# A change to a kernel

A Trainium2 kernel in Tile for eight cores. Each change is traced through the code before it is run; then its result is given, and at the end why.

## The inputs

From the reference program:

~~~python
D_MODEL = 1024
BATCH = 1
SEQ = 256
DEPTH = 2
N_A = DEPTH // 2
N_B = DEPTH - N_A
N_DENSE = (DEPTH + 1) // 2
N_MOE = DEPTH // 2
CONV_WIDTH = 3
HEAD_DIM = 64
N_HEADS = D_MODEL // (2 * HEAD_DIM)
V_DIM = 2 * HEAD_DIM
D_FF = 256 * ((8 * D_MODEL // 3 + 255) // 256)
N_EXPERTS = 8
TOP_K = 2
D_FF_EXPERT = 7 * D_MODEL // 2
Q_BLOCK = 128
EPS = 1e-6
kernel_name = "yoco_shortconv_diffattn_moe"
_drawn_inputs = setup_float32
def setup_float32(seed: int = 0) -> dict:
    key = jax.random.key(0)
    ks = jax.random.split(key, 24)
    D = D_MODEL
    f32 = jnp.float32
    def nrm(k, shape, scale):
        return jax.random.normal(k, shape, f32) * scale
    def gain(k, shape):
        return 1.0 + 0.02 * jax.random.normal(k, shape, f32)
    kv_width = 2 * N_HEADS * HEAD_DIM + N_HEADS * V_DIM
    return {
        "x": jax.random.normal(ks[0], (BATCH, SEQ, D), f32),
        "ln_mix": gain(ks[1], (DEPTH, D)),
        "ln_ffn": gain(ks[2], (DEPTH, D)),
        "conv_w_in": nrm(ks[3], (N_A, D, 3 * D), D ** -0.5),
        "conv_w": nrm(ks[4], (N_A, CONV_WIDTH, D), CONV_WIDTH ** -0.5),
        "conv_w_out": nrm(ks[5], (N_A, D, D), D ** -0.5),
        "ln_kv": gain(ks[6], (D,)),
        "w_kv": nrm(ks[7], (D, kv_width), D ** -0.5),
        "k_norm": gain(ks[8], (HEAD_DIM,)),
        "attn_w_q": nrm(ks[9], (N_B, D, 2 * N_HEADS * HEAD_DIM), D ** -0.5),
        "q_norm": gain(ks[10], (N_B, HEAD_DIM)),
        "lam_params": nrm(ks[11], (N_B, 4, HEAD_DIM), 0.1),
        "sub_norm": gain(ks[12], (N_B, V_DIM)),
        "attn_w_o": nrm(ks[13], (N_B, N_HEADS * V_DIM, D), (N_HEADS * V_DIM) ** -0.5),
        "ffn_w_gu": nrm(ks[14], (N_DENSE, D, 2 * D_FF), D ** -0.5),
        "ffn_w_down": nrm(ks[15], (N_DENSE, D_FF, D), D_FF ** -0.5),
        "router_w": nrm(ks[16], (N_MOE, D, N_EXPERTS), D ** -0.5),
        "moe_w_gu": nrm(ks[17], (N_MOE, N_EXPERTS, D, 2 * D_FF_EXPERT), D ** -0.5),
        "moe_w_down": nrm(ks[18], (N_MOE, N_EXPERTS, D_FF_EXPERT, D), D_FF_EXPERT ** -0.5),
    }
def setup_float32(seed=0):
    import zlib
    import numpy as np
    out = dict(_drawn_inputs(seed))
    spreads = {}
    factors = {'ln_kv': 2.851, 'k_norm': 4.676, 'q_norm': 2.86, 'sub_norm': 3.72}
    for name, (base, spread) in spreads.items():
        noise = np.random.default_rng([zlib.crc32(name.encode()), seed]).standard_normal(out[name].shape)
        drawn = base * np.exp(spread * noise) if base else spread * noise
        out[name] = __import__('jax').numpy.asarray(drawn.astype(out[name].dtype))
    for name, factor in factors.items():
        out[name] = (out[name] * factor).astype(out[name].dtype)
    return out
def setup_inputs():
    return {k: jnp.asarray(v).astype(jnp.bfloat16) for k, v in setup_float32(0).items()}
~~~

## The kernel

This version passes the check below. Parts that the changes do not touch are left out, as marked.

~~~python
import math
import concourse.bass as bass
from concourse import mybir
C8 = ("core_a", "core_b", "hbm")
BF = mybir.dt.bfloat16
F16 = mybir.dt.float16
F32 = mybir.dt.float32
I32 = mybir.dt.int32
AF = mybir.ActivationFunctionType
OP = mybir.AluOpType
AX = mybir.AxisListType
RG = [list(range(8))]
EPS = 1e-6
LAM_INIT = 0.8 - 0.6 * math.exp(-0.3)
OUTSTANDING = 4
def input_shard_spec():
    return {
        "conv_w": (None, None, C8),
        "conv_w_out": (None, None, C8),
        "attn_w_q": (None, None, C8),
        "attn_w_o": (None, None, C8),
        "ffn_w_down": (None, C8, None),
        "router_w": (None, C8, None),
        "moe_w_gu": (None, C8, None, None),
        "moe_w_down": (None, C8, None, None),
    }
def kernel(tc, ins, outs):
    nc = tc.nc
    V, S, G, T, SP = nc.vector, nc.scalar, nc.gpsimd, nc.tensor, nc.sync
    pid_sp = SP.partition_id()
    pid_v = V.partition_id()
    with (
        tc.sbuf_pool(name="big", bufs=1) as big,
        tc.sbuf_pool(name="const", bufs=1) as cp,
        tc.sbuf_pool(name="work", bufs=1) as wk,
    ):
        CH = 8 * 2 * 256 * 2
        DN0 = 14 * CH
        class Region:
            def __init__(self, lo, hi):
                self.p, self.hi = lo, hi
            def __call__(self, shape, dt, name):
                n = mybir.dt.size(dt)
                for d in shape[1:]:
                    n *= d
                t = big.tile(list(shape), dt, name=name, offset=self.p)
                self.p += (n + 31) // 32 * 32
                assert self.p <= self.hi, (name, self.p, self.hi)
                return t
        wgu = [None] * 14
        D = Region(DN0, DN0 + 57344)
        E = Region(9 * CH, 14 * CH)
        w_in = D([128, 8, 3, 128], BF, "w_in")
        w_out = D([128, 8, 128], BF, "w_out")
        w_fgu = D([128, 8, 2, 352], BF, "w_fgu")
        w_fdn = D([128, 3, 1024], BF, "w_fdn")
        w_kv = D([128, 8, 2, 128], BF, "w_kv")
        w_q = D([128, 8, 128], BF, "w_q")
# ... lines 59 to 63 left out
        B = Region(DN0, DN0 + 31 * 1024)
# ... lines 65 to 69 left out
        x3m = wk.tile([128, 8, 2, 74], F32, name="x3m")
        x3a = x3m[:, :, :, 0:64].bitcast(F16)
        NS = mybir.DependencyInfo(mybir.DependencyClass.NoSync, mybir.DependencyReason.DATA)
        def behind(a, b, why="order"):
            tc.add_manual_dep(a.ins, b.ins.name, NS, reason=why)
        fence = [None, []]
        def actf(out, in_, func, **kw):
            i = S.activation(out, in_, func, **kw)
            if fence[0] is not None:
                behind(i, fence[0], "table")
            fence[1].append(i)
            return i
        def table(name):
            p = S.preload_act_table_set(name)
            for i in fence[1]:
                behind(p, i, "table")
            fence[0], fence[1] = p, []
        table("natural_log_exp_and_others")
        g0 = cp.tile([16, 128], BF, name="g0")
        g2 = cp.tile([3, 128], BF, name="g2")
        xr = ins["x"][0].rearrange("(t p) d -> p t d", p=128)
        for t in range(2):
            (SP if t == 0 else S).dma_start(out=x_sb[:, t, :], in_=xr[:, t, :])
            if t == 0:
                S.dma_start(out=g0[:], in_=ins["ln_mix"].rearrange("a (r p) -> (a r) p", p=128))
        zw = cp.tile([128, 512], BF, name="zw")
        V.memset(zw[:], 0.0)
        idf = cp.tile([128, 128], F32, name="idf")
        V.memset(idf[:], 0.0)
        G.affine_select(out=idf[:], in_=idf[:], compare_op=OP.not_equal, fill=1.0, base=0, pattern=[[-1, 128]], channel_multiplier=1)
        idb = cp.tile([128, 128], BF, name="idb")
        V.tensor_copy(out=idb[:], in_=idf[:])
        g1 = cp.tile([27, 128], BF, name="g1")
        G.dma_start(out=g2[:], in_=ins["conv_w"][0])
        G.dma_start(out=g1[0:16, :], in_=ins["ln_ffn"].rearrange("a (r p) -> (a r) p", p=128))
        G.dma_start(out=g1[16:24, :], in_=ins["ln_kv"].rearrange("(r p) -> r p", p=128))
        G.dma_start(out=g1[24:25, :], in_=ins["sub_norm"][:, :])
        kq = ins["k_norm"].rearrange("(a d) -> a d", a=1)
        G.dma_start(out=g1[25:26, :].rearrange("a (b d) -> a b d", b=2), in_=kq.unsqueeze(1).broadcast_to([1, 2, 64]))
        G.dma_start(out=g1[26:27, :].rearrange("a (b d) -> a b d", b=2), in_=ins["q_norm"][:, :].unsqueeze(1).broadcast_to([1, 2, 64]))
        w_r = cp.tile([128, 8], BF, name="w_r")
        G.dma_start(out=w_r[:], in_=ins["router_w"][0])
        lp = cp.tile([1, 4, 64], BF, name="lp")
        G.dma_start(out=lp[:], in_=ins["lam_params"][:, :, :])
        xo = cp.tile([128, 2, 128], BF, name="xo")
        own = bass.ds(pid_sp * 128, 128)
        last = []
        def wload(out, in_):
            d = SP.dma_start(out=out, in_=in_)
            if len(last) >= OUTSTANDING:
                tc.add_manual_dep(
                    d.ins, last[-OUTSTANDING].ins.name,
                    mybir.DependencyInfo(mybir.DependencyClass.Sync, mybir.DependencyReason.DATA),
                    reason="pace",
                )
            last.append(d)
            return d
        cin = ins["conv_w_in"][0].rearrange("(k p) (j f) -> p k j f", p=128, j=3)
        def halves(out, in_):
            for h in range(2):
                wload(out[:, h * 4:h * 4 + 4], in_[:, h * 4:h * 4 + 4])
        for j in (0, 1, 2):
            wload(w_in[:, :, j, :], cin[:, :, j, own])
        halves(w_out[:], ins["conv_w_out"][0].rearrange("(k p) f -> p k f", p=128))
        fgu = ins["ffn_w_gu"][0].rearrange("(k p) (j f) -> p k j f", p=128, j=2)
        for kk in range(2):
            for j in range(2):
                wload(w_fgu[:, kk * 4:kk * 4 + 4, j, :], fgu[:, kk * 4:kk * 4 + 4, j, bass.ds(pid_sp * 352, 352)])
        fdn = ins["ffn_w_down"][0]
        for i in range(2):
            wload(w_fdn[:, i, :], fdn[i * 128:i * 128 + 128])
        wload(w_fdn[0:96, 2, :], fdn[256:352])
        kv = ins["w_kv"].rearrange("(k p) (j f) -> p k j f", p=128, j=2)
        halves(w_kv[:, :, 0], kv[:, :, 0, own])
        halves(w_q[:], ins["attn_w_q"][0].rearrange("(k p) f -> p k f", p=128))
        halves(w_kv[:, :, 1], kv[:, :, 1, own])
        halves(w_o[:], ins["attn_w_o"][0].rearrange("(k p) f -> p k f", p=128))
        mgu = ins["moe_w_gu"][0, 0].rearrange("(k p) f -> p k f", p=128)
        def load_chunk(c):
            wgu[c] = big.tile([128, 8, 2, 256], BF, name=f"wgu{c}", offset=c * CH)
            for j in range(2):
                for kk in range(2):
                    wload(wgu[c][:, kk * 4:kk * 4 + 4, j, :], mgu[:, kk * 4:kk * 4 + 4, j * 3584 + c * 256:j * 3584 + c * 256 + 256])
        for c in range(9):
            load_chunk(c)
        mdn = ins["moe_w_down"][0, 0].rearrange("(k p) f -> p k f", p=128)
        def const(shape, dt, name):
            return cp.tile(shape, dt, name=name)
        eps = const([128, 1], F32, "eps")
        V.memset(eps[:], EPS)
        eps2 = const([128, 1], F32, "eps2")
        V.memset(eps2[:], EPS * EPS)
        idh = const([128, 128], F16, "idh")
        V.tensor_copy(out=idh[:], in_=idf[:])
        onef = const([128, 128], F32, "onef")
        V.memset(onef[:], 1.0)
        ones = const([128, 128], BF, "ones")
        V.memset(ones[:], 1.0)
        idh8 = const([128, 128], F16, "idh8")
        V.tensor_scalar(out=idh8[:], in0=idf[:], scalar1=0.125, scalar2=None, op0=OP.mult)
        zero = const([128, 1], F32, "zero")
        V.memset(zero[:], 0.0)
        epso = const([128, 128], BF, "epso")
        V.memset(epso[:], 128.0 * EPS)
        bones = const([128, 128], BF, "bones")
        V.memset(bones[:], 0.0)
        V.memset(bones[0:64, 0:64], 256.0)
        V.memset(bones[64:128, 64:128], 256.0)
        maskb = const([128, 128], BF, "maskb")
        G.memset(maskb[:], 0.0)
        G.affine_select(out=maskb[:], in_=maskb[:], compare_op=OP.is_ge, fill=-1e30, base=0, pattern=[[-1, 128]], channel_multiplier=1)
        tri = const([128, 128], BF, "tri")
        G.memset(tri[:], 0.0)
        G.affine_select(out=tri[:], in_=tri[:], compare_op=OP.is_ge, fill=1.0, base=0, pattern=[[-1, 128]], channel_multiplier=1)
        iota = const([128, 256], F16, "iota")
        G.iota(iota[:], pattern=[[1, 256]], base=1, channel_multiplier=0, allow_small_or_imprecise_dtypes=True)
        own8 = const([128, 8], F32, "own8")
        V.memset(own8[:], 0.0)
        V.memset(own8[:, bass.ds(pid_v, 1)], 1.0)
        hE = wk.tile([128, 8, 256], BF, name="hE")
        act = [wk.tile([128, 256], BF, name=f"act{m}") for m in range(2)] + [None] * 26
        def rsqrt_from(out, ss, scale, bias=None):
            actf(out, ss, AF.Ln, bias=(eps if bias is None else bias)[:], scale=scale)
            actf(out, out, AF.Exp, scale=-0.5)
        with (
            tc.psum_pool(name="ups", bufs=1) as pp,
            tc.collective(replica_groups=RG, shared_outs=[bza[:], x1a[:], dra[:], x2a[:], oa[:], x3m[:]], sems=6) as cc,
        ):
            nx = [0]
            def send(dst, src, repeat=None, rearrange=None):
                sem = cc.sems[nx[0]]
                nx[0] += 1
                if rearrange:
                    inc = cc.remote_dma_broadcast_einops(dst, src, remote_sem=sem, rearrange=rearrange)
                else:
                    inc = cc.remote_dma_broadcast_einops(dst, src, remote_sem=sem, repeat=repeat or "R p f -> S p R f")
                cc.wait_inc(sem, inc, acquire=[dst])
            def ps(tag="mm", bufs=5, shape=(128, 512), dt=F32):
                return pp.tile(list(shape), dt, name="ps_" + tag, tag=tag, bufs=bufs)
            pw = pp.tile([128, 512], F32, name="pw", bufs=1)
            def warm(n, after=None):
                for _ in range(n):
                    i = T.matmul(pw[:], lhsT=zw[:, 0:128], rhs=zw[:], start=True, stop=True)
                    if after is not None:
                        behind(i, after, "warm")
                return i
            def warm_on(n, rhs):
                for _ in range(n):
                    T.matmul(pw[:, 0:256], lhsT=zw[:, 0:128], rhs=rhs, start=True, stop=True)
            w0 = warm(7)
            tg = ps("tp", 2, (128, 1024), BF)
            behind(T.transpose(tg[:, 0:16], g0[:], idb[0:16, 0:16]), w0)
            gA = const([128, 16], F32, "gA")
            V.tensor_copy(out=gA[:], in_=tg[:, 0:16])
            ss0 = wk.tile([128, 2], F32, name="ss0")
            r0 = wk.tile([128, 2], F32, name="r0")
            for t in range(2):
                actf(junk[:], x_sb[:, t, :], AF.Square, accum_out=ss0[:, t:t + 1])
            for kk in range(4):
                tp = ps("tp", 2, (128, 1024), BF)
                for i in range(2):
                    for t in range(2):
                        i_ = T.transpose(tp[:, i * 256 + t * 128:i * 256 + t * 128 + 128], x_sb[:, t, (kk * 2 + i) * 128:(kk * 2 + i) * 128 + 128], idb[:])
                        behind(i_, w0)
                for i in range(2):
                    k = kk * 2 + i
                    hT = V.tensor_scalar(out=h0T[:, k, :], in0=tp[:, i * 256:i * 256 + 256], scalar1=gA[:, k:k + 1], scalar2=None, op0=OP.mult)
                    if k == 5:
                        h5 = hT
            rsqrt_from(r0[:], ss0[:], 1.0 / 1024)
            dg = E([128, 2, 128], F32, "dg")
            pR0 = ps()
            for t in range(2):
                behind(V.tensor_scalar(out=dg[:, t, :], in0=idf[:], scalar1=r0[:, t:t + 1], scalar2=None, op0=OP.mult), h5)
                T.matmul(pR0[:, t * 128:t * 128 + 128], lhsT=onef[:], rhs=dg[:, t, :], start=True, stop=True)
            R0 = E([128, 256], F32, "R0")
            R0q = E([128, 256], F32, "R0q")
            actf(R0q[:], pR0[:, 0:256], AF.Square)
            actf(R0[:], pR0[:, 0:256], AF.Copy)
            tg = ps("tp", 2, (128, 1024), BF)
            T.transpose(tg[:, 0:3], g2[:], idb[0:3, 0:3])
            gC = const([128, 3], F32, "gC")
            V.tensor_copy(out=gC[:], in_=tg[:, 0:3])
            def mm8(out, w, rhs):
                for k in range(8):
                    i = T.matmul(out, lhsT=w(k), rhs=rhs(k), start=(k == 0), stop=(k == 7))
                return i
            pc, pv, pb = ps(), ps(), ps()
            for j, pt in ((0, pb), (1, pc), (2, pv)):
                i = mm8(pt[:, 0:256], lambda k: w_in[:, k, j, :], lambda k: h0T[:, k, :])
            warm(6, i)
            bR = E([128, 256], F32, "bR")
# ... lines 262 to 268 left out
            V.tensor_scalar(out=z[:], in0=up[:, 0:256], scalar1=gC[:, 0:1], scalar2=None, op0=OP.mult)
            V.scalar_tensor_tensor(out=z[:], in0=up[:, 1:257], scalar=gC[:, 1:2], in1=z[:], op0=OP.mult, op1=OP.add)
            V.scalar_tensor_tensor(out=z[:], in0=up[:, 2:258], scalar=gC[:, 2:3], in1=z[:], op0=OP.mult, op1=OP.add)
            bz = E([128, 256], F16, "bz")
            bzi = V.tensor_tensor(out=bz[:], in0=z[:], in1=bR[:], op=OP.mult)
            warm_on(10, bz[:])
            send(bza[:], bz[:])
            tg = ps("tp", 2, (128, 1024), BF)
            T.transpose(tg[:, 0:27], g1[:], idb[0:27, 0:27])
            gB = const([128, 27], F32, "gB")
            V.tensor_copy(out=gB[:], in_=tg[:, 0:27])
            xT = wk.tile([128, 256], F32, name="xT")
            behind(V.tensor_copy(out=xo[:], in_=x_sb[:, :, bass.ds(pid_v * 128, 128)]), bzi)
            tp = ps("tp", 2, (128, 1024), BF)
            for t in range(2):
                T.transpose(tp[:, t * 128:t * 128 + 128], xo[:, t, :], idb[:])
            actf(xT[:], tp[:, 0:256], AF.Copy)
            fgs = E([128, 8, 2, 352], F16, "fgs")
# ... lines 287 to 293 left out
            x1 = wk.tile([128, 256], F32, name="x1")
# ... lines 295 to 297 left out
            sqi = [None]
            def squares(xa, name, reg):
                sq = reg([128, 8, 256], BF, "sq" + name)
                for q in range(4):
                    a = xa[:, 2 * q:2 * q + 2, :]
                    if q % 2 == 0:
                        actf(sq[:, 2 * q:2 * q + 2, :], a, AF.Square)
                    else:
                        sqi[0] = V.tensor_tensor(out=sq[:, 2 * q:2 * q + 2, :], in0=a, in1=a, op=OP.mult)
                return sq
# ... lines 308 to 324 left out
            gq = wk.tile([128, 2], F32, name="gq")
# ... lines 326 to 328 left out
            gown = wk.tile([128, 1], F32, name="gown")
            gsel = wk.tile([128, 8], F32, name="gsel")
            behind(V.tensor_tensor(out=gsel[:], in0=gB[:, 8:16], in1=own8[:], op=OP.mult), sqi[0])
            V.tensor_reduce(out=gown[:], in_=gsel[:], axis=AX.X, op=OP.add)
            w_rg = wk.tile([128, 8], F16, name="w_rg")
# ... lines 334 to 361 left out
            lt = wk.tile([1, 2, 64], F32, name="lt")
            lti = V.tensor_tensor(out=lt[:], in0=lp[:, 0::2, :], in1=lp[:, 1::2, :], op=OP.mult)
            lsum = wk.tile([1, 2], F32, name="lsum")
            V.tensor_reduce(out=lsum[:], in_=lt[:], axis=AX.X, op=OP.add)
            actf(lsum[:], lsum[:], AF.Exp)
            nl1 = wk.tile([1, 1], F32, name="nl1")
# ... lines 368 to 374 left out
            x2m = wk.tile([128, 256], F16, name="x2m")
            V.tensor_tensor(out=x2m[:], in0=px2[:, 0:256], in1=x1[:], op=OP.add)
            x2 = wk.tile([128, 256], F32, name="x2")
# ... lines 378 to 380 left out
            nlam = wk.tile([128, 1], F32, name="nlam")
            T.matmul(px2[:, 256:257], lhsT=onef[0:1, :], rhs=nl1[:], start=True, stop=True)
            V.tensor_copy(out=nlam[:], in_=px2[:, 256:257])
            x2t = wk.tile([128, 2, 128], F32, name="x2t")
            tp = ps("tp", 2, (128, 512), F32)
# ... lines 386 to 401 left out
            ssq2 = wk.tile([128, 2], F32, name="ssq2")
# ... lines 403 to 417 left out
            rq = wk.tile([128, 2, 2], F32, name="rq")
# ... lines 419 to 421 left out
            rt2 = wk.tile([128, 2], F32, name="rt2")
# ... lines 423 to 429 left out
            for qb in (1, 0):
                nk = 128 * (qb + 1)
                pss = [ps(), ps()]
                nmx = wk.tile([128, 2], F32, name="nmx", tag="nmx", bufs=2)
                ssm = wk.tile([128, 2], F32, name="ssm", tag="ssm", bufs=2)
                pe = B([128, 2, 256], F32, f"pe{qb}")
                for c in range(2):
# ... lines 437 to 439 left out
                    V.tensor_tensor(out=nmx[:, c:c + 1], in0=nmx[:, c:c + 1], in1=rq[:, qb, c:c + 1], op=OP.mult)
                    actf(pe[:, c, 0:nk], pss[c][:, 0:nk], AF.Exp, bias=nmx[:, c:c + 1], scale=rq[:, qb, c:c + 1], accum_out=ssm[:, c:c + 1])
                if qb == 1:
                    for t in range(2):
                        V.tensor_scalar(out=vsb[:, t, :], in0=pvv[:, t * 128:t * 128 + 128], scalar1=rt2[:, t:t + 1], scalar2=None, op0=OP.mult)
                rc = wk.tile([128, 2], F32, name="rc", tag="rc", bufs=2)
                V.reciprocal(rc[:, 0:1], ssm[:, 1:2])
                V.scalar_tensor_tensor(out=rc[:, 1:2], in0=ssm[:, 0:1], scalar=nlam[:], in1=rc[:, 0:1], op0=OP.mult, op1=OP.mult)
                asb = B([128, 256], F16, f"asb{qb}")
                V.scalar_tensor_tensor(out=asb[:, 0:nk], in0=pe[:, 1, 0:nk], scalar=rc[:, 1:2], in1=pe[:, 0, 0:nk], op0=OP.mult, op1=OP.add)
                tp = ps("tp", 2, (128, 1024), F16)
                for kb in range(qb + 1):
                    T.transpose(tp[:, kb * 128:kb * 128 + 128], asb[:, kb * 128:kb * 128 + 128], idh[:])
                ai = V.tensor_copy(out=aT[:, 0:qb + 1, qb * 128:qb * 128 + 128], in_=tp[:, 0:nk].rearrange("p (a f) -> p a f", a=qb + 1))
                dgi = V.tensor_scalar(out=dgo[:, qb, :], in0=idf[:], scalar1=ssm[:, 0:1], scalar2=ssm[:, 0:1], op0=OP.mult, op1=OP.mult)
                if qb == 1:
                    d1 = dgi
            behind(d1, ai)
            behind(dgi, ai)
            po = ps()
            T.matmul(po[:, 0:256], lhsT=vsb[:, 0, :], rhs=aT[:, 0, :], start=True, stop=True)
            T.matmul(po[:, 128:256], lhsT=vsb[:, 1, :], rhs=aT[:, 1, 128:256], start=False, stop=True, skip_group_check=True)
            osq = B([128, 256], BF, "osq")
            actf(osq[:], po[:, 0:256], AF.Square)
            pos_ = ps()
            T.matmul(pos_[:, 0:256], lhsT=ones[:], rhs=osq[:], start=True, stop=True)
            for t in range(2):
                i = T.matmul(pos_[:, t * 128:t * 128 + 128], lhsT=epso[:], rhs=dgo[:, t, :], start=False, stop=True, skip_group_check=True)
            warm(6, i)
            Ro = B([128, 256], F32, "Ro")
# ... lines 470 to 476 left out
            x3c = B([128, 256], F16, "x3c")
            V.tensor_tensor(out=x3c[:], in0=px3[:, 0:256], in1=x2[:], op=OP.add)
            x3s = B([128, 256], BF, "x3s")
            V.tensor_tensor(out=x3s[:], in0=x3c[:], in1=x3c[:], op=OP.mult)
# ... lines 481 to 487 left out
            for t in range(2):
                T.matmul(pl[:, t * 16:t * 16 + 8], lhsT=x3c[:, t * 128:(t + 1) * 128], rhs=w_rg[:], start=True, stop=True)
                i = T.matmul(pl[:, t * 16 + 8:t * 16 + 9], lhsT=x3s[:, t * 128:(t + 1) * 128], rhs=ones[:, 0:1], start=True, stop=True)
            V.tensor_tensor(out=x3t[:, :, 0:64].bitcast(F16), in0=pt3[:, 0:256].rearrange("p (t f) -> p t f", t=2), in1=x2t[:], op=OP.add)
            actf(x3f[:, :, 0:9], pl[:, 0:32].rearrange("p (t f) -> p t f", t=2)[:, :, 0:9], AF.Copy)
            send(x3m[:], x3t[:], "R p t f -> S p R t f")
        with tc.psum_pool(name="mps", bufs=1) as mp:
            GB = [mp.tile([128, 512], F32, name=f"gb{i}") for i in range(4)]
            for _ in range(3):
                for i in range(4):
                    T.matmul(GB[i][:], lhsT=zw[:, 0:128], rhs=zw[:], start=True, stop=True)
            for i in range(6):
                T.matmul(GB[i % 4][:], lhsT=zw[:, 0:128], rhs=x3a[:, 0:2, :, :], start=True, stop=True)
            def ps(tag="m", bufs=2, shape=(128, 512), dt=F32):
                return mp.tile(list(shape), dt, name="mp_" + tag, tag=tag, bufs=bufs)
            lg = wk.tile([128, 2, 10], F32, name="lg")
            V.tensor_reduce(out=lg[:], in_=x3m[:, :, :, 64:74].rearrange("p r t f -> p t f r"), axis=AX.X, op=OP.add)
            r3 = wk.tile([128, 2], F32, name="r3")
            rsqrt_from(r3[:], lg[:, :, 8], 1.0 / 1024)
            table("silu_and_others")
            x3n = B([128, 2, 8, 128], BF, "x3n")
            top = wk.tile([128, 2, 8], F32, name="top")
            lo = wk.tile([128, 2], F32, name="lo")
            lsel = wk.tile([128, 2, 8], F32, name="lsel")
            for t in range(2):
                V.max(out=top[:, t, :], in_=lg[:, t, 0:8])
            V.tensor_tensor(out=lsel[:], in0=lg[:, :, 0:8], in1=own8[:].unsqueeze(1).broadcast_to([128, 2, 8]), op=OP.mult)
            V.tensor_reduce(out=lo[:], in_=lsel[:], axis=AX.X, op=OP.add)
            mk = wk.tile([128, 2], BF, name="mk")
            mki = V.tensor_tensor(out=mk[:], in0=lo[:], in1=top[:, :, 1], op=OP.is_ge)
            for t in range(2):
                behind(V.tensor_scalar(out=x3n[:, t], in0=x3a[:, :, t, :], scalar1=r3[:, t:t + 1], scalar2=None, op0=OP.mult), mki)
            pp_ = ps("pq", 1)
            T.matmul(pp_[:, 2:3], lhsT=ones[:], rhs=mk[:, 0:1], start=True, stop=False)
            T.matmul(pp_[:, 2:3], lhsT=ones[:], rhs=mk[:, 1:2], start=False, stop=True)
            T.matmul(pp_[:, 0:1], lhsT=tri[:], rhs=mk[:, 0:1], start=True, stop=True)
            T.matmul(pp_[:, 1:2], lhsT=tri[:], rhs=mk[:, 1:2], start=True, stop=False)
            ppi = T.matmul(pp_[:, 1:2], lhsT=ones[:], rhs=mk[:, 0:1], start=False, stop=True)
            for _ in range(4):
                behind(T.matmul(GB[3][:], lhsT=zw[:, 0:128], rhs=zw[:], start=True, stop=True), ppi)
            cnt = wk.tile([128, 1], I32, name="cnt")
            V.tensor_scalar(out=cnt[:], in0=pp_[:, 2:3], scalar1=1.0, scalar2=None, op0=OP.max)
            slot = wk.tile([128, 2], F32, name="slot")
            V.scalar_tensor_tensor(out=slot[:], in0=pp_[:, 0:2], scalar=1.0, in1=mk[:], op0=OP.add, op1=OP.mult)
            sel = B([128, 2, 256], BF, "sel")
            for t in range(2):
                V.tensor_scalar(out=sel[:, t, :], in0=iota[:], scalar1=slot[:, t:t + 1], scalar2=None, op0=OP.is_equal)
            nt = T.value_load(cnt[0:1, 0:1], min_val=1, max_val=256)
            sr = T.shape_register(0)
            T.move_shape([sr], [[(1, nt)]])
            def dyn(out, w, rhs, first, final):
                return T.matmul(out.shape_from_register(sr), lhsT=w, rhs=rhs.shape_from_register(sr), start=first, stop=final, skip_group_check=True)
            for k in range(8):
                ph = GB[k % 4]
                o = k // 4 * 256
                for t in range(2):
                    dyn(ph[:, o:o + 256], x3n[:, t, k, :], sel[:, t, :], t == 0, t == 1)
                if k % 2 == 0:
                    hi = V.tensor_scalar(out=hE[:, k, :], in0=ph[:, o:o + 256], scalar1=gB[:, 8 + k:9 + k], scalar2=None, op0=OP.mult)
                else:
                    actf(hE[:, k, :], ph[:, o:o + 256], AF.Copy, scale=gB[:, 8 + k:9 + k])
            gd = wk.tile([128, 2], F32, name="gd")
            behind(V.scalar_tensor_tensor(out=gd[:], in0=lo[:], scalar=2.0, in1=top[:, :, 0], op0=OP.mult, op1=OP.subtract), hi)
            V.tensor_tensor(out=gd[:], in0=gd[:], in1=top[:, :, 1], op=OP.subtract)
            V.tensor_tensor(out=gd[:], in0=gd[:], in1=r3[:], op=OP.mult)
            actf(gd[:], gd[:], AF.Tanh, scale=0.5)
            V.tensor_scalar(out=gd[:], in0=gd[:], scalar1=0.5, scalar2=0.5, op0=OP.mult, op1=OP.add)
            wdn = [big.tile([128, 28, 256], BF, name=f"wdn{j}", offset=DN0 + j * 28 * 512) for j in range(4)]
            for j in range(4):
                for kk in range(7):
                    wload(wdn[j][:, kk * 4:kk * 4 + 4, :], mdn[:, kk * 4:kk * 4 + 4, j * 256:j * 256 + 256])
            AR = Region(0, 2 * CH)
            selg = wk.tile([128, 2, 256], F16, name="selg")
            sgT = wk.tile([128, 2, 256], F16, name="sgT")
            for m in range(28):
                pg = GB[m % 4]
                if m >= 2:
                    act[m] = AR([128, 256], BF, f"act{m}")
                c, o = m // 2, m % 2 * 128
                for j in range(2):
                    for k in range(8):
                        dyn(pg[:, j * 256:j * 256 + 256], wgu[c][:, k, j, o:o + 128], hE[:, k, :], k == 0, k == 7)
                sg = wk.tile([128, 256], F16, name="sg", tag="sg", bufs=2)
                actf(sg[:], pg[:, 0:256], AF.Silu)
                V.tensor_tensor(out=act[m][:], in0=sg[:], in1=pg[:, 256:512], op=OP.mult)
                if m == 3:
                    for t in range(2):
                        V.tensor_scalar(out=selg[:, t, :], in0=iota[:], scalar1=slot[:, t:t + 1], scalar2=gd[:, t:t + 1], op0=OP.is_equal, op1=OP.mult)
                    tp = ps("tp", 1, (128, 1024), F16)
                    for st in range(2):
                        for t in range(2):
                            T.transpose(tp[:, st * 256 + t * 128:st * 256 + t * 128 + 128], selg[:, t, st * 128:st * 128 + 128], idh[:])
                    V.tensor_copy(out=sgT[:], in_=tp[:, 0:512].rearrange("p (a f) -> p a f", a=2))
            FR = Region(2 * CH, 6 * CH)
            WP = (768, 256)
            P = [FR([128, 2, w], F16, f"P{w}") for w in WP]
            Pr = [FR([128, 8, w // 4], F16, f"Pr{w}") for w in WP]
            Ob = [FR([128, w // 4], BF, f"Ob{w}") for w in WP]
            Oa = [FR([128, 8, w // 4], BF, f"Oa{w}") for w in WP]
            with tc.collective(replica_groups=RG, shared_outs=[p[:] for p in Pr + Oa], sems=4) as cc:
                prev = [None]
                def pe(i):
                    if prev[0] is not None:
                        behind(i, prev[0], "pe")
                    prev[0] = i
                    return i
                def scatter(h):
                    inc = cc.remote_dma_broadcast_einops(Pr[h][:], P[h][:].rearrange("p t (c f) -> p (t c) f", c=4), remote_sem=cc.sems[2 * h], rearrange="R p S f -> S p R f")
                    cc.wait_inc(cc.sems[2 * h], inc, acquire=[Pr[h][:]])
                def finish(h):
                    w = WP[h] // 4
                    pq = ps("pq", 1)
                    for r in range(8):
                        pe(T.matmul(pq[:, 0:w], lhsT=idh[:], rhs=Pr[h][:, r], start=(r == 0), stop=(r == 7)))
                    V.tensor_copy(out=Ob[h][:], in_=pq[:, 0:w])
                    inc = cc.remote_dma_broadcast_einops(Oa[h][:], Ob[h][:], remote_sem=cc.sems[2 * h + 1], repeat="R p f -> S p R f")
                    cc.wait_inc(cc.sems[2 * h + 1], inc, acquire=[Oa[h][:]])
                    SP.dma_start(
                        out=outs[0][0].rearrange("(t p) d -> p t d", p=128)[:, :, h * 768:h * 768 + WP[h]],
                        in_=Oa[h][:].rearrange("p (t c) f -> p t (c f)", t=2),
                    )
                def down(j, m0, m1):
                    for m in range(m0, m1):
                        for i in range(2):
                            pe(dyn(GB[2 * (j % 2) + i][:, 0:256], wdn[j][:, m, i * 128:i * 128 + 128], act[m][:], m == 0, m == 27))
                down(0, 0, 28)
                for j in range(4):
                    ysb = FR([128, 2, 256], F16, f"ysb{j}")
                    yT = FR([128, 2, 256], F16, f"yT{j}")
                    py = [GB[2 * (j % 2)], GB[2 * (j % 2) + 1]]
                    V.tensor_copy(out=yT[:, 0], in_=py[0][:, 0:256])
                    actf(yT[:, 1], py[1][:, 0:256], AF.Copy)
                    pf = [ps("pf", 2), ps("pf", 2)]
                    for t in range(2):
                        pe(T.matmul(pf[t][:, 0:256], lhsT=idh8[:], rhs=x3a[:, 2 * j:2 * j + 2, t, :], start=True, stop=False))
                    if j < 3:
                        down(j + 1, 0, 4)
                        tpy = ps("tp", 1, (128, 1024), F16)
                        tv = [tpy[:, 0:256], tpy[:, 256:512]]
                    else:
                        tv = [GB[st][:, 0:128].bitcast(F16) for st in range(2)]
                    for i in range(2):
                        for st in range(2):
                            pe(T.transpose(tv[st][:, i * 128:i * 128 + 128], yT[:, i, st * 128:st * 128 + 128], idh[:]))
                    V.tensor_copy(out=ysb[:, 0], in_=tv[0])
                    actf(ysb[:, 1], tv[1], AF.Copy)
                    if j < 3:
                        down(j + 1, 4, 12)
                    for st in range(2):
                        for t in range(2):
                            pe(T.matmul(pf[t][:, 0:256], lhsT=sgT[:, st, t * 128:t * 128 + 128], rhs=ysb[:, st, :], start=False, stop=(st == 1)))
                    h, o = j // 3, j % 3 * 256
                    V.tensor_copy(out=P[h][:, 0, o:o + 256], in_=pf[0][:, 0:256])
                    actf(P[h][:, 1, o:o + 256], pf[1][:, 0:256], AF.Copy)
                    if j >= 2:
                        scatter(h)
                    if j < 3:
                        down(j + 1, 12, 28)
                finish(0)
                for _ in range(8):
                    pe(T.matmul(GB[3][:, 256:512], lhsT=zw[:, 0:128], rhs=zw[:, 0:256], start=True, stop=True))
                finish(1)
~~~

## The check

Each version is built for the chip and then run in the instruction-level simulator with its race detector on. The run must end, and the outputs must be finite and agree with the reference within bounds. A version can fail by a data race, a semaphore race, a deadlock, NaN or inf, wrong values, a read of memory that it has not written, or a refusal by the build. The simulator fills memory that was never written with NaN and refuses most reads of bytes that still belong to an earlier tile. Tile gives a tile its slot at its first write; tiles of one tag take their slots in the order in which the code first writes them, while other ready work may be reordered; a deadlock over slots is found when the kernel is built.

## Change 1, to the kernel above

~~~diff
--- before.py
+++ after.py
@@ -12,7 +12,7 @@
 RG = [list(range(8))]
 EPS = 1e-6
 LAM_INIT = 0.8 - 0.6 * math.exp(-0.3)
-OUTSTANDING = 4
+OUTSTANDING = 6
 def input_shard_spec():
     return {
         "conv_w": (None, None, C8),
@@ -126,19 +126,19 @@
             return d
         cin = ins["conv_w_in"][0].rearrange("(k p) (j f) -> p k j f", p=128, j=3)
         def halves(out, in_):
-            for h in range(2):
-                wload(out[:, h * 4:h * 4 + 4], in_[:, h * 4:h * 4 + 4])
+            for h in range(4):
+                wload(out[:, h * 2:h * 2 + 2], in_[:, h * 2:h * 2 + 2])
         for j in (0, 1, 2):
-            wload(w_in[:, :, j, :], cin[:, :, j, own])
+            halves(w_in[:, :, j, :], cin[:, :, j, own])
         halves(w_out[:], ins["conv_w_out"][0].rearrange("(k p) f -> p k f", p=128))
         fgu = ins["ffn_w_gu"][0].rearrange("(k p) (j f) -> p k j f", p=128, j=2)
-        for kk in range(2):
+        for kk in range(4):
             for j in range(2):
-                wload(w_fgu[:, kk * 4:kk * 4 + 4, j, :], fgu[:, kk * 4:kk * 4 + 4, j, bass.ds(pid_sp * 352, 352)])
+                wload(w_fgu[:, kk * 2:kk * 2 + 2, j, :], fgu[:, kk * 2:kk * 2 + 2, j, bass.ds(pid_sp * 352, 352)])
         fdn = ins["ffn_w_down"][0]
-        for i in range(2):
-            wload(w_fdn[:, i, :], fdn[i * 128:i * 128 + 128])
-        wload(w_fdn[0:96, 2, :], fdn[256:352])
+        for i, n in enumerate((128, 128, 96)):
+            for f in (0, 512):
+                wload(w_fdn[0:n, i, f:f + 512], fdn[i * 128:i * 128 + n, f:f + 512])
         kv = ins["w_kv"].rearrange("(k p) (j f) -> p k j f", p=128, j=2)
         halves(w_kv[:, :, 0], kv[:, :, 0, own])
         halves(w_q[:], ins["attn_w_q"][0].rearrange("(k p) f -> p k f", p=128))
@@ -148,8 +148,7 @@
         def load_chunk(c):
             wgu[c] = big.tile([128, 8, 2, 256], BF, name=f"wgu{c}", offset=c * CH)
             for j in range(2):
-                for kk in range(2):
-                    wload(wgu[c][:, kk * 4:kk * 4 + 4, j, :], mgu[:, kk * 4:kk * 4 + 4, j * 3584 + c * 256:j * 3584 + c * 256 + 256])
+                halves(wgu[c][:, :, j, :], mgu[:, :, j * 3584 + c * 256:j * 3584 + c * 256 + 256])
         for c in range(9):
             load_chunk(c)
         mdn = ins["moe_w_down"][0, 0].rearrange("(k p) f -> p k f", p=128)
@@ -165,8 +164,6 @@
         V.memset(onef[:], 1.0)
         ones = const([128, 128], BF, "ones")
         V.memset(ones[:], 1.0)
-        idh8 = const([128, 128], F16, "idh8")
-        V.tensor_scalar(out=idh8[:], in0=idf[:], scalar1=0.125, scalar2=None, op0=OP.mult)
         zero = const([128, 1], F32, "zero")
         V.memset(zero[:], 0.0)
         epso = const([128, 128], BF, "epso")
@@ -187,6 +184,9 @@
         V.memset(own8[:], 0.0)
         V.memset(own8[:, bass.ds(pid_v, 1)], 1.0)
         hE = wk.tile([128, 8, 256], BF, name="hE")
+        yTs = [wk.tile([128, 2, 256], F16, name=f"yT{j}") for j in range(2)]
+        for yT in yTs:
+            G.memset(yT[:], 0.0)
         act = [wk.tile([128, 256], BF, name=f"act{m}") for m in range(2)] + [None] * 26
         def rsqrt_from(out, ss, scale, bias=None):
             actf(out, ss, AF.Ln, bias=(eps if bias is None else bias)[:], scale=scale)
@@ -532,9 +532,12 @@
             sel = B([128, 2, 256], BF, "sel")
             for t in range(2):
                 V.tensor_scalar(out=sel[:, t, :], in0=iota[:], scalar1=slot[:, t:t + 1], scalar2=None, op0=OP.is_equal)
-            nt = T.value_load(cnt[0:1, 0:1], min_val=1, max_val=256)
-            sr = T.shape_register(0)
-            T.move_shape([sr], [[(1, nt)]])
+            regs = {}
+            for e in (T, V, S):
+                nt = e.value_load(cnt[0:1, 0:1], min_val=1, max_val=256)
+                regs[e] = e.shape_register(0)
+                e.move_shape([regs[e]], [[(1, nt)]])
+            sr, srv, srs = regs[T], regs[V], regs[S]
             def dyn(out, w, rhs, first, final):
                 return T.matmul(out.shape_from_register(sr), lhsT=w, rhs=rhs.shape_from_register(sr), start=first, stop=final, skip_group_check=True)
             for k in range(8):
@@ -543,9 +546,18 @@
                 for t in range(2):
                     dyn(ph[:, o:o + 256], x3n[:, t, k, :], sel[:, t, :], t == 0, t == 1)
                 if k % 2 == 0:
-                    hi = V.tensor_scalar(out=hE[:, k, :], in0=ph[:, o:o + 256], scalar1=gB[:, 8 + k:9 + k], scalar2=None, op0=OP.mult)
+                    hi = V.tensor_scalar(out=hE[:, k, :].shape_from_register(srv), in0=ph[:, o:o + 256].shape_from_register(srv), scalar1=gB[:, 8 + k:9 + k], scalar2=None, op0=OP.mult)
                 else:
-                    actf(hE[:, k, :], ph[:, o:o + 256], AF.Copy, scale=gB[:, 8 + k:9 + k])
+                    actf(hE[:, k, :].shape_from_register(srs), ph[:, o:o + 256].shape_from_register(srs), AF.Copy, scale=gB[:, 8 + k:9 + k])
+            aux = wk.tile([128, 2], F32, name="aux")
+            auxi = wk.tile([128, 2], I32, name="auxi")
+            behind(V.tensor_scalar(out=aux[:, 0:1], in0=pp_[:, 2:3], scalar1=128.5, scalar2=255.0, op0=OP.is_gt, op1=OP.mult), hi)
+            behind(V.tensor_scalar(out=aux[:, 1:2], in0=pp_[:, 2:3], scalar1=-4.0, scalar2=360.0, op0=OP.mult, op1=OP.add), hi)
+            V.tensor_scalar(out=auxi[:], in0=aux[:], scalar1=0.0, scalar2=255.0, op0=OP.max, op1=OP.min)
+            n2 = T.value_load(auxi[0:1, 0:1], min_val=0, max_val=255)
+            nf = T.value_load(auxi[0:1, 1:2], min_val=0, max_val=255)
+            sr2, srf = T.shape_register(1), T.shape_register(2)
+            T.move_shape([sr2, srf], [[(1, n2 + 1)], [(1, nf + 1)]])
             gd = wk.tile([128, 2], F32, name="gd")
             behind(V.scalar_tensor_tensor(out=gd[:], in0=lo[:], scalar=2.0, in1=top[:, :, 0], op0=OP.mult, op1=OP.subtract), hi)
             V.tensor_tensor(out=gd[:], in0=gd[:], in1=top[:, :, 1], op=OP.subtract)
@@ -554,8 +566,8 @@
             V.tensor_scalar(out=gd[:], in0=gd[:], scalar1=0.5, scalar2=0.5, op0=OP.mult, op1=OP.add)
             wdn = [big.tile([128, 28, 256], BF, name=f"wdn{j}", offset=DN0 + j * 28 * 512) for j in range(4)]
             for j in range(4):
-                for kk in range(7):
-                    wload(wdn[j][:, kk * 4:kk * 4 + 4, :], mdn[:, kk * 4:kk * 4 + 4, j * 256:j * 256 + 256])
+                for kk in range(14):
+                    wload(wdn[j][:, kk * 2:kk * 2 + 2, :], mdn[:, kk * 2:kk * 2 + 2, j * 256:j * 256 + 256])
             AR = Region(0, 2 * CH)
             selg = wk.tile([128, 2, 256], F16, name="selg")
             sgT = wk.tile([128, 2, 256], F16, name="sgT")
@@ -578,6 +590,14 @@
                         for t in range(2):
                             T.transpose(tp[:, st * 256 + t * 128:st * 256 + t * 128 + 128], selg[:, t, st * 128:st * 128 + 128], idh[:])
                     V.tensor_copy(out=sgT[:], in_=tp[:, 0:512].rearrange("p (a f) -> p a f", a=2))
+            x3c2 = wk.tile([128, 2, 1024], F16, name="x3c2")
+            for t in range(2):
+                G.tensor_copy(out=x3c2[:, t].rearrange("p (r f) -> p r f", r=8), in_=x3a[:, :, t, :])
+            x3f2 = x3c2[:].rearrange("p t f -> p (t f)")
+            x3o = [wk.tile([128, w], F16, name=f"x3o{w}") for w in (192, 64)]
+            tq, cq = pid_v // 4, pid_v % 4
+            V.tensor_copy(out=x3o[0][:], in_=x3f2[:, bass.ds(tq * 1024 + cq * 192, 192)])
+            V.tensor_copy(out=x3o[1][:], in_=x3f2[:, bass.ds(tq * 1024 + cq * 64 + 768, 64)])
             FR = Region(2 * CH, 6 * CH)
             WP = (768, 256)
             P = [FR([128, 2, w], F16, f"P{w}") for w in WP]
@@ -594,38 +614,44 @@
                 def scatter(h):
                     inc = cc.remote_dma_broadcast_einops(Pr[h][:], P[h][:].rearrange("p t (c f) -> p (t c) f", c=4), remote_sem=cc.sems[2 * h], rearrange="R p S f -> S p R f")
                     cc.wait_inc(cc.sems[2 * h], inc, acquire=[Pr[h][:]])
-                def finish(h):
+                pqs = [ps("pq", 1), GB[0]]
+                def total(h, r0, r1):
                     w = WP[h] // 4
-                    pq = ps("pq", 1)
-                    for r in range(8):
-                        pe(T.matmul(pq[:, 0:w], lhsT=idh[:], rhs=Pr[h][:, r], start=(r == 0), stop=(r == 7)))
-                    V.tensor_copy(out=Ob[h][:], in_=pq[:, 0:w])
+                    for r in range(r0, r1):
+                        pe(T.matmul(pqs[h][:, 0:w], lhsT=idh[:], rhs=x3o[h][:] if r == 0 else Pr[h][:, r - 1], start=(r == 0), stop=(r == 8)))
+                def gather(h):
+                    w = WP[h] // 4
+                    V.tensor_copy(out=Ob[h][:], in_=pqs[h][:, 0:w])
                     inc = cc.remote_dma_broadcast_einops(Oa[h][:], Ob[h][:], remote_sem=cc.sems[2 * h + 1], repeat="R p f -> S p R f")
                     cc.wait_inc(cc.sems[2 * h + 1], inc, acquire=[Oa[h][:]])
                     SP.dma_start(
                         out=outs[0][0].rearrange("(t p) d -> p t d", p=128)[:, :, h * 768:h * 768 + WP[h]],
                         in_=Oa[h][:].rearrange("p (t c) f -> p t (c f)", t=2),
                     )
+                def fill():
+                    pe(T.matmul(tpw[:, 0:256].shape_from_register(srf), lhsT=zw[:, 0:128], rhs=zw[:, 0:256].shape_from_register(srf), start=True, stop=True, skip_group_check=True))
                 def down(j, m0, m1):
                     for m in range(m0, m1):
                         for i in range(2):
                             pe(dyn(GB[2 * (j % 2) + i][:, 0:256], wdn[j][:, m, i * 128:i * 128 + 128], act[m][:], m == 0, m == 27))
+                        if j == 3 and m >= 12 and m % 2 == 1 and m < 27:
+                            fill()
+                tpw = None
                 down(0, 0, 28)
                 for j in range(4):
                     ysb = FR([128, 2, 256], F16, f"ysb{j}")
-                    yT = FR([128, 2, 256], F16, f"yT{j}")
+                    yT = yTs[j % 2]
                     py = [GB[2 * (j % 2)], GB[2 * (j % 2) + 1]]
-                    V.tensor_copy(out=yT[:, 0], in_=py[0][:, 0:256])
-                    actf(yT[:, 1], py[1][:, 0:256], AF.Copy)
+                    V.tensor_copy(out=yT[:, 0].shape_from_register(srv), in_=py[0][:, 0:256].shape_from_register(srv))
+                    actf(yT[:, 1].shape_from_register(srs), py[1][:, 0:256].shape_from_register(srs), AF.Copy)
                     pf = [ps("pf", 2), ps("pf", 2)]
-                    for t in range(2):
-                        pe(T.matmul(pf[t][:, 0:256], lhsT=idh8[:], rhs=x3a[:, 2 * j:2 * j + 2, t, :], start=True, stop=False))
                     if j < 3:
                         down(j + 1, 0, 4)
                         tpy = ps("tp", 1, (128, 1024), F16)
                         tv = [tpy[:, 0:256], tpy[:, 256:512]]
                     else:
                         tv = [GB[st][:, 0:128].bitcast(F16) for st in range(2)]
+                        total(0, 0, 5)
                     for i in range(2):
                         for st in range(2):
                             pe(T.transpose(tv[st][:, i * 128:i * 128 + 128], yT[:, i, st * 128:st * 128 + 128], idh[:]))
@@ -633,17 +659,23 @@
                     actf(ysb[:, 1], tv[1], AF.Copy)
                     if j < 3:
                         down(j + 1, 4, 12)
-                    for st in range(2):
-                        for t in range(2):
-                            pe(T.matmul(pf[t][:, 0:256], lhsT=sgT[:, st, t * 128:t * 128 + 128], rhs=ysb[:, st, :], start=False, stop=(st == 1)))
+                    else:
+                        total(0, 5, 9)
+                    for t in range(2):
+                        pe(T.matmul(pf[t][:, 0:256], lhsT=sgT[:, 0, t * 128:t * 128 + 128], rhs=ysb[:, 0, :], start=True, stop=False, skip_group_check=True))
+                    for t in range(2):
+                        pe(T.matmul(pf[t][:, 0:256].shape_from_register(sr2), lhsT=sgT[:, 1, t * 128:t * 128 + 128], rhs=ysb[:, 1, :].shape_from_register(sr2), start=False, stop=True, skip_group_check=True))
                     h, o = j // 3, j % 3 * 256
                     V.tensor_copy(out=P[h][:, 0, o:o + 256], in_=pf[0][:, 0:256])
                     actf(P[h][:, 1, o:o + 256], pf[1][:, 0:256], AF.Copy)
                     if j >= 2:
                         scatter(h)
+                    if j == 2:
+                        tpw = ps("tp", 1, (128, 512), F32)
                     if j < 3:
                         down(j + 1, 12, 28)
-                finish(0)
-                for _ in range(8):
-                    pe(T.matmul(GB[3][:, 256:512], lhsT=zw[:, 0:128], rhs=zw[:, 0:256], start=True, stop=True))
-                finish(1)
+                gather(0)
+                for _ in range(6):
+                    fill()
+                total(1, 0, 9)
+                gather(1)
~~~

### Trace

1. The diff, hunk by hunk.
 - `OUTSTANDING` 4 to 6; `halves` now moves four pieces. `w_in`, `w_fgu`, `w_fdn`, `wgu[c]` and `wdn[j]` load in smaller pieces.
 - `idh8` goes; `yTs` (two F16 tiles in `wk`, zeroed on GpSimd) arrives.
 - `cnt` is loaded on T, V and S, with one shape register each. The `hE` writes take `srv`/`srs`.
 - New `aux`, `auxi`, `n2`, `nf`, and T registers 1 and 2.
 - New `x3c2`, `x3o`; `tq`, `cq` from `pid_v`.
 - `finish` splits into `total` and `gather`, using `pqs` (tag `pq`, and `GB[0]`). `fill` writes `tpw` (tag `tp`).
 - The `x3a` matmuls into `pf` go; the second `sgT` half runs with `sr2`.

2. Do the new pieces cover every byte? `halves` takes h = 0..3 with slices 0:2, 2:4, 4:6, 6:8, so all 8 k. `w_fgu` uses the same four pairs. For `w_fdn`, i = 0 takes rows 0..127 in columns 0:512 and 512:1024; i = 2 takes rows 256..351 into partitions 0..95, as before. `wdn`: kk = 13 gives 26:28, so all 28. Pacing makes load n wait on load n-6, always earlier on the same SP queue, so the pacing edges form no cycle. Each wait names its own earlier DMA, not a count shared by hand. Every byte that the old pieces loaded still has a writer.

3. Is unwritten `hE` read? Writers cover columns 0..nt-1 of each k, on V for even k and S for odd. The only printed reader is `dyn(... hE[:, k, :] ...)`, whose rhs takes `sr`. All three registers load `cnt[0:1, 0:1]`, which V wrote clamped by `op0=OP.max` to at least 1, so nt agrees on each engine. `value_load` on V and S reads SBUF after that write, and Tile places the wait. Closed by the equal nt.

4. What stands beyond nt in the GB banks? `actf(sg[:], pg[:, 0:256], AF.Silu)` reads all 256 columns. All four banks were first filled to 512 columns by matmuls with `lhsT=zw[:, 0:128]`, which is zero, so the tails are finite. The `act` tails are then finite too and are read only through `dyn`.

5. Are the `yT` tails valid? `yT[:, 0].shape_from_register(srv)` writes only nt columns, while the transposes read `yT[:, i, st * 128:st * 128 + 128]`, all 256. The `G.memset(yT[:], 0.0)` loop writes both tiles before the first use. At j = 0 and 2 `yTs[0]` serves, at 1 and 3 `yTs[1]`; nt never changes, so the tail stays zero on reuse. The rewrite at j = 2 meets the reads of j = 0's transposes, an ordinary WAR that Tile tracks. No NaN arises here.

6. Does `sr2` drop contributions? `aux[:, 0:1]` is (count > 128.5) × 255, giving `n2` = 0 or 255 and a width of 1 or 256. For count 128, no `slot` equals `iota` values 129..256, so `sgT[:, 1]` is all zero and the omitted product is zero. For count 129 the width is 256. The first `pf` matmul writes all 256 columns with `start=True`, so the copies into `P` read written data. The second adds where the bits are set, as the Trainium skill's PSUM page states for a matmul without `first_mm`. `pf[0]` and `pf[1]` are separate banks, so neither start clears the other's bits. `skip_group_check=True` is on both halves. Values hold.

7. `nf`: 360 - 4·count clamped to 0..255, so the fill width is 1..256. Count 1 gives 356, clamped to 255; count 90 gives 0. All integers are exact in F32 and convert to `I32` in `auxi`. Both `aux` reads of `pp_` are VectorE reads of PSUM with one tensor input, which is legal. They precede the `pq` tag's next tile, which is first written in `total(0, 0, 5)` and must wait for `pp_`'s release.

8. Does the residual arrive once, in the right place? Previously eight cores each added x3/8. Now core S adds its own slice in `total`, r = 0. `scatter` sends destination S the block (t, c) with S = 4t + c. `x3o[0]` starts at tq·1024 + cq·192; core 5 gives 1024 + 192 = 1216, which is t = 1, c = 1. `x3o[1]` for core 7 starts at 1024 + 192 + 768 = 1984, ends at 2048, inside. `x3c2[:, t]` orders features as r·128 + f, the order that the old `x3a[:, 2j:2j+2, t]` gave. GpSimd copies SBUF to SBUF, which it may do. Every partial sum r = 1..8 reads `Pr[h][:, r - 1]`, eight blocks. Correct sum.

9. Can the early `total(0, 0, 5)` hang? `scatter(0)` is issued at j = 2 (`h = 2 // 3 = 0`), before T reaches j = 3. Its data depends on `pf` of j = 2, whose matmuls precede in the `pe` chain. Every core sends block 0 before it waits for block 0, so no cross-core cycle forms. `acquire=[Pr[h][:]]` orders the reads after arrival.

10. PSUM slots: four GB, `pq` 1, `tp` 1, `pf` 2, eight banks. Tag `tp` goes m = 3's tile, `tpy` for j = 0, 1, 2, then `tpw`. `down(3, 0, 4)` and `down(3, 4, 12)` have m below 12, so `fill` is not called while `tpw` is None. First fill is m = 13, after `tpw = ps("tp", 1, (128, 512), F32)`, and the last inside `down` is m = 25. At j = 3 `tv` comes from GB, so `tp` is not asked for again. No slot cycle.

11. `GB[0]` serves `tv[0]` at j = 3 and then `total(1, 0, 9)`. `ysb[:, 0]` is copied out by V, and `pf` consumes it before `scatter(1)`, so the bank is free when `total(1)` starts with r = 0. Tile serializes V's read against T's write on the bank. `total(1)` ends with `stop=(r == 8)`, and V reads `pqs[1]` afterwards.

12. Space: growth is about 2048 (`yTs`) + 4096 (`x3c2`) + 512 (`x3o`) + 64 (`aux`, `auxi`) - 256 (`idh8`) = 6464 bytes. Printed `big` is 172032 bytes, `cp` about 6.8 KB and the old `wk` about 19 KB, so about 204.3 KB against about 212,800. Some tiles are declared in lines left out, so the total cannot be formed; the printed margin is over 8 KB. `FR` loses four `yT` and stays far inside 32768.

13. Operand legality: the register forms on V and S mirror the T form; `n2 + 1` and `pid_v // 4` are index expressions, which the printed code uses with `*`. The Trainium skill does not say more about shape registers. No printed line refutes them.

14. Weighed: no failure follows from any step. The riskiest new access is the transpose's full-width read of the partly written `yT`, closed by `G.memset(yT[:], 0.0)`; next is the narrowed `sr2` product, closed by zero `sgT` rows. Residual doubt is builder acceptance and hidden space. The forecast is a pass.

Verdict before the run: it passes the check (chance of passing: 77 in 100).

### Result

The version was refused by the build.

~~~text
AssertionError: this matmul with shape_from_register operands is refused. Verified on hardware, with 128 partitions in rhs and in out at tile_position (0, 0): bf16 without a perf_mode; fp8 DoubleRow / DoubleRowSwInterleave without is_transpose. Got perf_mode=None, rhs dtype float16, 128 partitions in rhs and 128 in out at (0, 0), is_transpose=false on TRN2
~~~

## Trying a fix

The message refuses a register-shaped matmul whose rhs is float16 with `perf_mode=None`; without a perf mode only bf16 is admitted. Its 128 partitions and position (0, 0) are within the verified form. Of the printed register matmuls, `dyn` reads `sel`, `hE` or `act`, all BF, and `fill` reads `zw`, also BF. The remaining one, added by the change, takes `rhs=ysb[:, 1, :].shape_from_register(sr2)`, and `ysb` is F16. The trace compared register forms but not dtypes. A repair has to supply bf16 to this product and keep its `sr2` width. A static width would pass too but would give up the narrowing. Only the second slot half needs the new dtype, so the first stays F16; its `sgT` half also becomes BF, matching the all-bf16 operands of `dyn`.

~~~diff
--- before.py
+++ after.py
@@ -571,5 +571,5 @@
             AR = Region(0, 2 * CH)
             selg = wk.tile([128, 2, 256], F16, name="selg")
-            sgT = wk.tile([128, 2, 256], F16, name="sgT")
+            sgT = [wk.tile([128, 256], dt, name=f"sgT{st}") for st, dt in enumerate((F16, BF))]
             for m in range(28):
                 pg = GB[m % 4]
@@ -590,5 +590,6 @@
                         for t in range(2):
                             T.transpose(tp[:, st * 256 + t * 128:st * 256 + t * 128 + 128], selg[:, t, st * 128:st * 128 + 128], idh[:])
-                    V.tensor_copy(out=sgT[:], in_=tp[:, 0:512].rearrange("p (a f) -> p a f", a=2))
+                    for st in range(2):
+                        V.tensor_copy(out=sgT[st][:], in_=tp[:, st * 256:st * 256 + 256])
             x3c2 = wk.tile([128, 2, 1024], F16, name="x3c2")
             for t in range(2):
@@ -640,5 +641,5 @@
                 down(0, 0, 28)
                 for j in range(4):
-                    ysb = FR([128, 2, 256], F16, f"ysb{j}")
+                    ysb = [FR([128, 256], dt, f"ysb{j}_{st}") for st, dt in enumerate((F16, BF))]
                     yT = yTs[j % 2]
                     py = [GB[2 * (j % 2)], GB[2 * (j % 2) + 1]]
@@ -656,6 +657,6 @@
                         for st in range(2):
                             pe(T.transpose(tv[st][:, i * 128:i * 128 + 128], yT[:, i, st * 128:st * 128 + 128], idh[:]))
-                    V.tensor_copy(out=ysb[:, 0], in_=tv[0])
-                    actf(ysb[:, 1], tv[1], AF.Copy)
+                    V.tensor_copy(out=ysb[0][:], in_=tv[0])
+                    actf(ysb[1][:], tv[1], AF.Copy)
                     if j < 3:
                         down(j + 1, 4, 12)
@@ -663,7 +664,7 @@
                         total(0, 5, 9)
                     for t in range(2):
-                        pe(T.matmul(pf[t][:, 0:256], lhsT=sgT[:, 0, t * 128:t * 128 + 128], rhs=ysb[:, 0, :], start=True, stop=False, skip_group_check=True))
+                        pe(T.matmul(pf[t][:, 0:256], lhsT=sgT[0][:, t * 128:t * 128 + 128], rhs=ysb[0][:], start=True, stop=False, skip_group_check=True))
                     for t in range(2):
-                        pe(T.matmul(pf[t][:, 0:256].shape_from_register(sr2), lhsT=sgT[:, 1, t * 128:t * 128 + 128], rhs=ysb[:, 1, :].shape_from_register(sr2), start=False, stop=True, skip_group_check=True))
+                        pe(T.matmul(pf[t][:, 0:256].shape_from_register(sr2), lhsT=sgT[1][:, t * 128:t * 128 + 128], rhs=ysb[1][:].shape_from_register(sr2), start=False, stop=True, skip_group_check=True))
                     h, o = j // 3, j % 3 * 256
                     V.tensor_copy(out=P[h][:, 0, o:o + 256], in_=pf[0][:, 0:256])
~~~

Every printed register matmul now has bf16 operands, so the refusal should go. The split tiles take the same bytes as before. The new rounding touches only slots 129 to 256, which hold nothing on a core with at most 128 chosen tokens, and the PSUM sum stays fp32. What remains is a fault after this build stop: total space, or an ordering fault among the early `total`, `fill` and the shared `GB[0]`. None shows in the printed lines. Chance of passing: 80 in 100.

The patched version passed the check.

The run confirms that the build accepts the `sr2` product and that the values stay within bounds; the patched version was not run on a chip. The patch cures the fault for the check: the operand really is bf16. It gives up F16 precision for slots 129 to 256 and keeps the `sr2` width. `sgT` and `ysb` changed together.

## Why change 1 failed

The rule comes from the message: without a `perf_mode`, this form of matmul is accepted with a bf16 rhs. Before the change, the product over `ysb` ran with static operands (`rhs=ysb[:, st, :]`), and matmuls took register shapes only inside `dyn`, over BF data. The change gave the F16 operand a register shape.

On a chip. The build refuses this version, so no program exists and nothing reaches a chip.

The trace in hindsight. Step 13 stopped short. Its "the register forms on V and S mirror the T form" drew no refusal, and the patched version keeps those forms. But it looked at V, S and index expressions, and did not set down the dtype of each new register-shaped T operand. Step 6 visited the refused matmul itself ("Does `sr2` drop contributions?") and tested width, zero rows and bank bits, not the operand's type.

The printed contrast between `dyn`'s BF operands and the F16 `ysb` marked an untried combination, though the exact rule lies in the builder.

Step 14 is where the false conclusion stands: "no failure follows from any step". It named "builder acceptance" as residual doubt but tied it to no operand, and for the `sr2` product it weighed only the narrowed width. Step 6's argument about width and zero rows holds, and the patched version still relies on it, with the second halves of `ysb` and `sgT` now BF. The trace named no second fault, and the run showed none.

To carry over. When a change gives a matmul `shape_from_register` operands, check its rhs dtype: in this build the form without a `perf_mode`, with 128 partitions in rhs and in out at tile_position (0, 0), is accepted with a bf16 rhs and refused with a float16 one.
